# A change to a kernel

A Trainium2 kernel in raw Bass. Each change is traced through the code before it is run; then its result is given, and at the end why.

## The inputs

From the reference program:

~~~python
D_MODEL = 1024
BATCH = 1
SEQ = 1024
DEPTH = 1
DSWA_PATTERNS = ((128, 1), (512, 4), (2048, 16))
DSWA_GROUPS = 3
DSWA_HEADS = 4
DSWA_HEAD_DIM = 64
DSWA_BLOCK = 128
CONV_CH = 256
CONV_WIDTH = 31
GLA_HEADS = 4
GLA_DK = 64
GLA_DV = 128
GLA_GATE_RANK = 16
GLA_TAU = 16.0
GLA_CHUNK = 64
SB_HEADS = 4
SB_HEAD_DIM = 64
SB_BLOCK = 128
N_BRANCH = 4
D_FF = 4 * D_MODEL
NORM_EPS = 1e-6
A_QK = DSWA_GROUPS * DSWA_HEADS * DSWA_HEAD_DIM
A_OUT = DSWA_HEADS * DSWA_HEAD_DIM
C_QK = GLA_HEADS * GLA_DK
C_V = GLA_HEADS * GLA_DV
D_W = SB_HEADS * SB_HEAD_DIM
IN_SPLITS = (A_QK, A_QK, A_QK, 2 * CONV_CH, C_QK, C_QK, C_V, C_V, GLA_GATE_RANK, D_W, D_W, D_W, N_BRANCH * D_MODEL)
IN_WIDTH = sum(IN_SPLITS)
kernel_name = "hybrid_gated_parallel_mixer_block"
_drawn_inputs = setup_inputs
def setup_inputs(seed: int = 0) -> dict:
    key = jax.random.key(seed)
    ks = jax.random.split(key, 26)
    L, D = DEPTH, D_MODEL
    def nrm(k, shape, scale):
        return jax.random.normal(k, shape, jnp.float32) * scale
    def gain(k, shape):
        return 1.0 + nrm(k, shape, 0.05)
    return {
        "x": nrm(ks[0], (BATCH, SEQ, D), 1.0),
        "c": nrm(ks[1], (BATCH, D), 1.0),
        "w_ada": nrm(ks[2], (L, D, 6 * D), 0.5 * D ** -0.5),
        "b_ada": nrm(ks[3], (L, 6 * D), 0.02),
        "g_mix": gain(ks[4], (L, D)),
        "w_in": nrm(ks[5], (L, D, IN_WIDTH), D ** -0.5),
        "q_gain": gain(ks[6], (L, DSWA_HEAD_DIM)),
        "k_gain": gain(ks[7], (L, DSWA_HEAD_DIM)),
        "conv_w": nrm(ks[8], (L, CONV_WIDTH, CONV_CH), CONV_WIDTH ** -0.5),
        "conv_b": nrm(ks[9], (L, CONV_CH), 0.02),
        "conv_ln_g": gain(ks[10], (L, CONV_CH)),
        "conv_ln_b": nrm(ks[11], (L, CONV_CH), 0.02),
        "gla_w_gate": nrm(ks[12], (L, GLA_GATE_RANK, C_QK), GLA_GATE_RANK ** -0.5),
        "gla_b_gate": nrm(ks[13], (L, C_QK), 0.1),
        "gla_o_gain": gain(ks[14], (L, GLA_DV)),
        "w_br_a": nrm(ks[15], (L, A_OUT, D), A_OUT ** -0.5),
        "w_br_b": nrm(ks[16], (L, CONV_CH, D), CONV_CH ** -0.5),
        "w_br_c": nrm(ks[17], (L, C_V, D), C_V ** -0.5),
        "w_br_d": nrm(ks[18], (L, D_W, D), D_W ** -0.5),
        "w_out": nrm(ks[19], (L, D, D), D ** -0.5),
        "g_mlp": gain(ks[20], (L, D)),
        "w_up": nrm(ks[21], (L, D, D_FF), D ** -0.5),
        "w_down": nrm(ks[22], (L, D_FF, D), D_FF ** -0.5),
    }
def setup_inputs(seed=0):
    import zlib
    import numpy as np
    out = dict(_drawn_inputs(seed))
    spreads = {}
    factors = {'q_gain': 8.0,
     'k_gain': 8.0,
     'conv_b': 8.0,
     'conv_ln_g': 5.552,
     'conv_ln_b': 27.231,
     'gla_b_gate': 4.487,
     'gla_o_gain': 5.514}
    for name, (base, spread) in spreads.items():
        noise = np.random.default_rng([zlib.crc32(name.encode()), seed]).standard_normal(out[name].shape)
        drawn = base * np.exp(spread * noise) if base else spread * noise
        out[name] = __import__('jax').numpy.asarray(drawn.astype(out[name].dtype))
    for name, factor in factors.items():
        out[name] = (out[name] * factor).astype(out[name].dtype)
    return out
~~~

## The kernel

This version passes the check below. Parts that the changes do not touch are left out, as marked.

~~~python
from contextlib import ExitStack
import concourse.bass as bass
from concourse import mybir
F32 = mybir.dt.float32
F32R = mybir.dt.float32r
U8 = mybir.dt.uint8
I32 = mybir.dt.int32
ACT = mybir.ActivationFunctionType
ALU = mybir.AluOpType
AX = mybir.AxisListType
P = 128
D = 1024
S = 1024
KT = D // P
HALF = 512
# ... lines 16 to 19 left out
RANK = 16
COL_LOW = 34 * P
COL_D = COL_LOW + RANK
COL_GATES = COL_D + 6 * P
R_AQ, R_AK, R_AV, R_CONV, R_CQ, R_CK, R_CV, R_CR, R_DQ, R_DK, R_DV, R_LOW = 0, 6, 12, 18, 22, 24, 26, 30, 34, 36, 38, 40
PROJ_ROWS = 40 * P + RANK
Y_A, Y_B, Y_C, Y_D = 0, 2, 4, 8
Y_TILES = 10
Y_FIRST = [Y_A, Y_B, Y_C, Y_D, Y_TILES]
V_BADA, V_GMIX, V_GMLP, V_CB, V_LNG, V_LNB, V_BG, V_OG, V_QG, V_KG, V_C = 0, 48, 56, 64, 66, 68, 70, 72, 73, 74, 75
V_ROWS = V_C + KT
N_MOD = 48
M_SH1, M_SC1, M_GT1, M_SH2, M_SC2, M_GT2 = 0, 8, 16, 24, 32, 40
class Kernel:
    in_use = []
def sems(nc, ctx, *names):
    Kernel.in_use += [nc.alloc_semaphore(n) for n in names]
    return Kernel.in_use[-len(names):]
def recycle_semaphores(nc):
    nc.clear_and_free_semaphores(Kernel.in_use)
    Kernel.in_use = []
    nc.all_engine_barrier()
def feature_tiles(ap):
    return ap.rearrange("(t p) c -> p t c", p=P)
ADA_COLS = 2
ADA_RING = 2
# ... lines 46 to 52 stand in the diff
    AHEAD = 3
    T1, T2, T4, T3 = range(4)
    def __init__(self, nc, k, dense, ctx, at):
        KB = 1024
        self.nc, self.k, self.dense = nc, k, dense
        self.t_full = [at(f"pr_t_full{i}", kb * KB, [P, 4, HALF]) for i, kb in enumerate((102, 32, 0, 16))]
        self.t_lo = [at(f"pr_t_lo{i}", kb * KB, [P, 4, HALF], F32R) for i, kb in enumerate((102, 32, 0, 16))]
# ... lines 60 to 70 stand in the diff
        self.stored = sems(nc, ctx, *(f"pr_stored{s}" for s in range(4)))
    def block(self, rows, kh, th):
        return rows[:, 4 * kh:4 * kh + 4, th * HALF:(th + 1) * HALF]
    def weight(self, p, i):
        raw = self.raw[p % 2]
        return {self.P1: raw[:, 0:4, 0:P], self.P6: self.sums[:, 1], self.P2: raw[:, 4:8, 0:P], self.P5: self.sums[:, 0],
                self.P7: self.sums[:, 2], self.P3: self.sums[:, 3], self.P4: raw[:, 4:8, P:2 * P]}[i]
    def tokens(self, i):
        h_hi, h_lo = self.k.h_hi, self.k.h_lo
        if i in (self.P1, self.P2, self.P3):
            kh, th = {self.P1: (0, 0), self.P2: (1, 0), self.P3: (1, 1)}[i]
            return self.block(h_hi, kh, th), self.block(h_lo, kh, th)
        t = {self.P6: self.T2, self.P5: self.T1, self.P7: self.T3, self.P4: self.T4}[i]
        return self.t_hi[t], self.t_lo[t]
    def load(self, sp, p):
        if p == 0:
# ... lines 87 to 93 stand in the diff
            act.wait_ge(self.raw_in[p % 2], 16 * (p // 2 + 1))
        else:
            act.wait_ge(self.sum_step, 4 * p + {self.P5: 1, self.P6: 2, self.P7: 3, self.P3: 4}[i])
        if q >= self.RING:
            act.wait_ge(self.done, q - self.RING + 1)
        self.nc.scalar.activation(self.hi[:, q % self.RING], self.weight(p, i), ACT.Copy).then_inc(self.hi_ready, 1)
    def low(self, dve, q):
        p, i = divmod(q, self.EACH)
        dve.wait_ge(self.hi_ready, q + 1)
        self.nc.vector.tensor_tensor(self.lo[:, q % self.RING], self.weight(p, i), self.hi[:, q % self.RING].bitcast(F32), ALU.subtract).then_inc(self.lo_ready, 1)
    def sum_pair(self, dve, p, part):
        raw = self.raw[p % 2]
        a11, a12, a21, a22 = raw[:, 0:4, 0:P], raw[:, 4:8, 0:P], raw[:, 0:4, P:2 * P], raw[:, 4:8, P:2 * P]
        s1, s2, s3, s4 = (self.sums[:, s] for s in range(4))
        if part == 0:
            dve.wait_ge(self.raw_in[p % 2], 16 * (p // 2 + 1))
            if p >= 1:
                dve.wait_ge(self.lo_ready, self.EACH * (p - 1) + self.P3 + 1)
            self.nc.vector.tensor_tensor(s1, a21, a22, ALU.add).then_inc(self.sum_step, 1)
            dve.wait_ge(self.sum_step, 4 * p + 1)
            self.nc.vector.tensor_tensor(s2, s1, a11, ALU.subtract).then_inc(self.sum_step, 1)
        else:
            self.nc.vector.tensor_tensor(s3, a11, a21, ALU.subtract).then_inc(self.sum_step, 1)
            dve.wait_ge(self.sum_step, 4 * p + 2)
            self.nc.vector.tensor_tensor(s4, a12, s2, ALU.subtract).then_inc(self.sum_step, 1)
    def bank(self, open_ps, i):
        return {self.P1: self.dense.ps[:, 0, :], self.P2: self.dense.ps[:, 0, :], self.P6: self.dense.ps[:, 1, :],
                self.P5: open_ps[:, 2, :], self.P3: open_ps[:, 2, :], self.P7: open_ps[:, 3, :], self.P4: open_ps[:, 3, :]}[i]
    def product(self, pe, open_ps, q):
# ... lines 123 to 141 left out
        hi, lo = self.tokens(i)
        split_product(self.nc, self.bank(open_ps, i), self.hi[:, q % self.RING], self.lo[:, q % self.RING], hi, lo,
                      first=not again, reopened=again).then_inc(self.done, 1)
    def keep(self, act, open_ps, q):
# ... lines 146 to 155 left out
        out = {self.P1: self.x1, self.P2: self.c11, self.P5: self.x5}[i]
        self.nc.scalar.activation(out[:, :], self.bank(open_ps, i), ACT.Copy).then_inc(self.copied, 1)
    def join(self, dve, open_ps, q):
# ... lines 159 to 161 left out
        dve.wait_ge(self.done, q + 1)
        bank = self.bank(open_ps, i)
        if i == self.P6:
            dve.wait_ge(self.copied, 3 * p + 1)
            if p >= 1:
                dve.wait_ge(self.joined, 5 * p)
            self.nc.vector.tensor_tensor(self.u2[:, :], bank, self.x1[:, :], ALU.add).then_inc(self.joined, 1)
        if i == self.P7:
            dve.wait_ge(self.copied, 3 * p + 3)
            if p >= 1:
                dve.wait_ge(self.stored[3], 16 * p)
            self.nc.vector.tensor_tensor(self.c22[:, :], bank, self.x5[:, :], ALU.add).then_inc(self.joined, 1)
            dve.wait_ge(self.joined, 5 * p + 2)
            self.nc.vector.tensor_tensor(self.c22[:, :], self.c22[:, :], self.u2[:, :], ALU.add).then_inc(self.joined, 1)
        if i == self.P3:
            if p >= 1:
                dve.wait_ge(self.stored[1], 16 * p)
            self.nc.vector.tensor_tensor(self.c12[:, :], bank, self.u2[:, :], ALU.add).then_inc(self.joined, 1)
        if i == self.P4:
            if p >= 1:
                dve.wait_ge(self.stored[2], 16 * p)
            self.nc.vector.tensor_tensor(self.c21[:, :], bank, self.u2[:, :], ALU.add).then_inc(self.joined, 1)
    def store(self, sp, p, part):
        tile, half, src = ((0, 0, self.c11), (0, 1, self.c12), (1, 0, self.c21), (1, 1, self.c22))[part]
        if part == 0:
# ... lines 187 to 193 stand in the diff
    def __init__(self, nc, k, ctx, w_in):
        self.nc, self.k = nc, k
        self.w_view = w_in[0].rearrange("(t p) n -> p t n", p=P)
        self.raw = ctx.enter_context(nc.sbuf_tensor("dn_raw", [P, 2, KT, P], F32))
        self.hi = ctx.enter_context(nc.sbuf_tensor("dn_hi", [P, 2, KT, P], F32R))
        self.lo = ctx.enter_context(nc.sbuf_tensor("dn_lo", [P, 2, KT, P], F32R))
        self.out = ctx.enter_context(nc.sbuf_tensor("dn_out", [P, 2, HALF], F32))
        self.ps = ctx.enter_context(nc.psum_tensor("dn_ps", [P, 2, HALF], F32))
        self.loaded = [nc.alloc_semaphore(f"dn_loaded{s}") for s in range(self.SLOTS)]
        self.stored = [nc.alloc_semaphore(f"dn_stored{h}") for h in range(NH)]
        self.hi_ready, self.lo_ready, self.done, self.copied = (
            nc.alloc_semaphore(f"dn_{s}") for s in ("hi_ready", "lo_ready", "done", "copied"))
# ... lines 206 to 217 stand in the diff
        self.raw_x, self.hi_x, self.lo_x = raw, hi, lo
    def slot(self, j):
        return j if j < self.SLOTS else j % 2
    def before(self, j):
        return j - 4 if j < 6 else j - 2
    def at(self, own, extra, j):
        s, width = self.slot(j), self.tiles[j][1]
        return own[:, s, :, 0:width] if s < 2 else extra[:, s - 2, :, 0:width]
    def raw_at(self, j):
        return self.at(self.raw, self.raw_x if j < self.SLOTS else None, j)
    def hi_at(self, j):
        return self.at(self.hi, self.hi_x if j < self.SLOTS else None, j)
    def lo_at(self, j):
        return self.at(self.lo, self.lo_x if j < self.SLOTS else None, j)
    def load(self, sp, j):
        column, width, row = self.tiles[j]
        if j >= self.SLOTS:
            sp.wait_ge(self.lo_ready, self.before(j) + 1)
        sp.dma_start(self.raw_at(j), self.w_view[:, :, column:column + width]).then_inc(self.loaded[self.slot(j)], 16)
    def split(self, act, j):
        act.wait_ge(self.loaded[self.slot(j)], 16 if j < self.SLOTS else 16 * (j // 2))
        if j >= self.SLOTS:
            act.wait_ge(self.done, NH * (self.before(j) + 1))
        self.nc.scalar.activation(self.hi_at(j), self.raw_at(j), ACT.Copy).then_inc(self.hi_ready, 1)
    def low(self, pool, j):
# ... lines 243 to 258 left out
    def store(self, sp, j, h):
        column, width, row = self.tiles[j]
        if j < self.first_gate:
            dest = self.k.proj[row * P:row * P + width, h * HALF:(h + 1) * HALF]
# ... lines 263 to 285 left out
            self.served += 1
    def lower(self, pool, halves):
        while self.lowered < halves:
            j, h = self.first_gate + self.lowered // NH, self.lowered % NH
            if h == 0 and j + 1 < len(self.tiles):
                self.low(pool, j + 1)
            self.lowered += 1
    def move(self, sp, halves):
        while self.moved < halves:
            j, h = self.first_gate + self.moved // NH, self.moved % NH
            if h == 0 and j + 2 < len(self.tiles):
                self.load(sp, j + 2)
            self.store(sp, j, h)
            self.moved += 1
    def finish(self, sp, tiles):
        for h in range(NH):
            sp.wait_ge(self.stored[h], 16 * (tiles - self.early))
CONV_CH = 256
CONV_WIDTH = 31
def stage_front(nc, k, dense, x, c, w_ada, b_ada, g_mix, g_mlp, conv_w, conv_b, ln_g, ln_b, b_gate, o_gain, q_gain, k_gain):
    PAD = CONV_WIDTH - 1
    C = CONV_CH // P
    N_TILES = dense.first_gate
    CHUNKS = [(M_SH1 + f, M_SC1 + f) for f in range(0, KT, ADA_COLS)]
    OPEN_CHUNKS = len(CHUNKS)
    CHUNKS += [(m, m + ADA_COLS) for m in range(M_GT1, N_MOD, 2 * ADA_COLS)]
# ... lines 312 to 321 stand in the diff
        vec_rows = ctx.enter_context(nc.sbuf_tensor("vec_rows", [P, P], F32))
        convw_rows = ctx.enter_context(nc.sbuf_tensor("convw_rows", [31, 2 * P], F32))
        c_rows = ctx.enter_context(nc.sbuf_tensor("c_rows", [KT, P], F32))
        ada_sum = ctx.enter_context(nc.sbuf_tensor("ada_sum", [P, 2, 2 * ADA_COLS * P], F32))
        ss = ctx.enter_context(nc.sbuf_tensor("fr_ss", [P, S // P], F32))
        rinv_x = ctx.enter_context(nc.sbuf_tensor("fr_rinv", [P, S // P], F32))
        base = -(-nc.sbuf_base // 64) * 64
        def at(name, offset, shape, dt=F32):
            return nc.alloc_sbuf_tensor_at(name, shape, dt, offset=base + offset)
        KB = 1024
        ada = at("ada", 0, [P, ADA_RING, KT, 2, ADA_COLS * P])
        raw_x = at("dn_raw_x", 32 * KB, [P, 2, KT, P])
        hi_x = at("dn_hi_x", 40 * KB, [P, 2, KT, P], F32R)
        lo_x = at("dn_lo_x", 48 * KB, [P, 2, KT, P], F32R)
        xn = at("xn", 56 * KB, [P, KT, S])
        x_own = at("x_rows", 88 * KB, [P, X_OWN, D])
        x_lent = nc.alloc_sbuf_tensor_at("x_lent", [P, S // P - X_OWN, D], F32, offset=k.h_base + 3 * KT * S * 2)
        x_square = at("x_square", 104 * KB, [P, D])
        hf = at("hf", 100 * KB, [P, 2, S])
        acc = at("cv_acc", 56 * KB, [P, C, S])
        centred = at("cv_centred", 64 * KB, [P, C, S])
        sq = at("cv_sq", 72 * KB, [P, C, S])
        sg = at("cv_gate", 80 * KB, [P, C, S])
        padded = at("cv_padded", 88 * KB, [P, C, PAD + S])
        rinv = at("cv_rinv", 98 * KB, [P, S])
        dense.use_extra(raw_x, hi_x, lo_x)
        pairs = Pairs(nc, k, dense, ctx, at)
# ... lines 349 to 361 left out
        padding, sig_ready, gated, tapped, mean_done, centred_ready, squared, var_done, logged, rooted, normed, scaled, swished, cv_out = sems(
# ... lines 363 to 366 left out
        TT = S // P
# ... lines 368 to 389 left out
        def _(sp):
# ... lines 391 to 397 left out
                    sp.dma_start(ada[:, slot, rows, i], ada_view[:, rows, m * P:(m + ADA_COLS) * P]).then_inc(ada_in[2 * slot + part], 16)
            for tt in range(5):
                load_x(tt)
            sp.wait_ge(vec_zeroed, 1)
            for row, src in vec[vec_first:]:
                sp.dma_start(vec_rows[row:row + src.shape[0], :], src).then_inc(vec_in, 16)
            for row, src in ((V_QG, q_gain), (V_KG, k_gain)):
                for h in range(2):
                    sp.dma_start(vec_rows[row:row + 1, 64 * h:64 * h + 64], src).then_inc(vec_in, 16)
            sp.dma_start(convw_rows[:, :], conv_w[0]).then_inc(vec_in, 16)
            load_chunk(0, 0)
            load_x(5)
            load_chunk(0, 1)
            load_x(6)
            load_x(7)
            dense.load(sp, 0)
            dense.load(sp, 1)
            load_chunk(1, 0)
            dense.load(sp, 2)
            load_chunk(1, 1)
            for n in range(2, OPEN_CHUNKS):
                for part in range(2):
                    load_chunk(n, part)
            dense.load(sp, 3)
            for j in range(dense.SLOTS, N_TILES + 2):
                dense.load(sp, j)
# ... lines 424 to 430 stand in the diff
                if j - 2 >= dense.early:
                    dense.store(sp, j - 2, 0)
                    if j - 2 < N_TILES - 1:
                        dense.store(sp, j - 2, 1)
                if j == FIRST_TAIL - 1:
                    sp.wait_ge(cv_out, C)
                    sp.dma_start(feature_tiles(k.mix[Y_B * P:Y_C * P, :]), acc[:, :, :]).then_inc(k.conv_stored, 16)
                if j - 2 == FIRST_TAIL - 1:
                    for p in range(Pairs.COUNT):
                        pairs.store(sp, p, 0)
                        if p + 2 < Pairs.COUNT:
                            pairs.load(sp, p + 2)
                        for part in (3, 1, 2):
                            pairs.store(sp, p, part)
            for part in range(4):
                sp.wait_ge(pairs.stored[part], 16 * Pairs.COUNT)
        @block.gpsimd
        def _(pool):
            nc.gpsimd.memset(k.ident[:, :], 0.0)
            nc.gpsimd.memset(k.ones[:, :], 1.0)
            nc.gpsimd.memset(k.eps[:, :], EPS)
            nc.gpsimd.memset(k.reach[:, :], 1.0).then_inc(const_step, 1)
            pool.wait_ge(const_step, 1)
            nc.gpsimd.affine_select(out=k.ident[:, :], in_=k.ident[:, :], compare_op=ALU.not_equal, fill=1.0,
                                    base=0, pattern=[[-1, P]], channel_multiplier=1).then_inc(const_ready, 1)
# ... lines 456 to 460 left out
        def _(act):
# ... lines 462 to 476 left out
            for row, src in vec[0:vec_first]:
                act.dma_start(vec_rows[row:row + src.shape[0], :], src).then_inc(vec_in, 16)
# ... lines 479 to 512 left out
            for j in range(C):
# ... lines 514 to 518 left out
            for j in range(C, 2 * C):
                for h in range(NH):
                    act.wait_ge(dense.done, NH * j + h + 1)
                    src = open_bank(j, h) if j < OPENING else dense.ps[:, h, :]
                    nc.scalar.activation(sg[:, j - C, h * HALF:(h + 1) * HALF], src, ACT.Sigmoid).then_inc(dense.copied, 1)
            for j in range(2 * C, N_TILES):
                dense.copy(act, j, 0)
                if j == FIRST_TAIL - 1:
                    act.wait_ge(cv_out, C)
                    for q in range(Pairs.AHEAD):
# ... lines 529 to 532 left out
                for t in HIGH_AFTER.get(j, ()):
                    act.wait_ge(pairs.t_step, {Pairs.T1: 3, Pairs.T2: 5, Pairs.T4: 7, Pairs.T3: 9}[t])
                    nc.scalar.activation(pairs.t_hi[t][:, :, :], pairs.t_full[t][:, :, :], ACT.Copy).then_inc(pairs.t_hi_ready, 1)
                if j == FIRST_TAIL - 1:
                    act.wait_ge(k.conv_stored, 16)
                    for q in range(N_PRODUCTS):
                        if q + Pairs.AHEAD < N_PRODUCTS:
                            pairs.high(act, q + Pairs.AHEAD)
                        pairs.keep(act, open_ps, q)
                if j == SQUARE_AFTER:
                    act.wait_ge(centred_ready, C)
                    nc.scalar.activation(sq[:, :, :].rearrange(flat), centred[:, :, :].rearrange(flat), ACT.Square).then_inc(squared, 1)
                if j == VAR_AFTER:
# ... lines 546 to 550 left out
                if j == SWISH_AFTER:
                    for c in range(C):
# ... lines 553 to 555 left out
        def _(pe):
# ... lines 557 to 597 left out
            def statistic(values, done):
                for c in range(C):
                    for h in range(NH):
                        last = nc.tensor.matmul(ps_stat[:, h, :], k.ones[:, :], values[:, c, h * HALF:(h + 1) * HALF], start=(c == 0), stop=(c == C - 1))
# ... lines 602 to 612 left out
            nc.tensor.transpose(ps_v[:, 0:P], vec_rows[:, :], k.ident[:, :])
            for c2 in range(2):
                last = nc.tensor.transpose(ps_v[:, P + 32 * c2:P + 32 * c2 + 31], convw_rows[:, c2 * P:(c2 + 1) * P], k.ident[0:31, 0:31])
            last.then_inc(vec_turned, 1)
            turn(5)
            sum_chunk(0)
            turn(6)
            turn(7)
            opening(0)
            opening(1, chunk=1, after=2)
            for n in range(1, OPEN_CHUNKS - 1):
                opening(2 * n)
                opening(2 * n + 1, chunk=n + 1, after=1)
            opening(KT - 2)
            opening(KT - 1)
            for j in range(OPENING, N_TILES):
                if j == FIRST_TAIL:
                    pe.wait_ge(dense.copied, NH * j)
                    for q in range(N_PRODUCTS):
                        pairs.product(pe, open_ps, q)
                    pe.wait_ge(pairs.copied, 3 * Pairs.COUNT)
                    pe.wait_ge(pairs.joined, 5 * (Pairs.COUNT - 1) + 1)
                for h in range(NH):
                    dense.half(pe, j, h)
                if j in SUM_AFTER:
                    sum_chunk(OPEN_CHUNKS + SUM_AFTER.index(j))
# ... lines 639 to 645 stand in the diff
        def _(dve):
            def scale_rows(tt):
                dve.wait_ge(x_rooted, tt + 1)
                nc.vector.tensor_scalar(x_rows(tt), x_rows(tt), rinv_x[:, tt:tt + 1], None, ALU.mult).then_inc(x_scaled, 1)
            def take(tt):
                dve.wait_ge(turned, 2 * tt + 2)
                nc.vector.tensor_copy(xn[:, 4:8, tt * P:(tt + 1) * P], turned_view(tt, 1)).then_inc(taken_dve, 1)
            def chain(n, first=0, last=KT):
                if first == 0 and n >= 2:
                    dve.wait_ge(ada_done, n - 1)
                for kt in range(first, last):
                    if kt % PART == 0:
                        dve.wait_ge(ada_in[2 * (n % ADA_RING) + kt // PART], 32 * (n // ADA_RING + 1))
                    ck = k.cols[:, V_C + kt:V_C + kt + 1]
                    total = ada_sum[:, n % 2, :]
                    part = ada[:, n % ADA_RING, kt].rearrange("p i c -> p (i c)")
                    if kt == 0:
                        ins = nc.vector.tensor_scalar(total, part, ck, None, ALU.mult)
                    else:
                        dve.wait_ge(ada_step, n * KT + kt)
                        ins = nc.vector.scalar_tensor_tensor(out=total, in0=part, scalar=ck, in1=total, op0=ALU.mult, op1=ALU.add)
                    ins.then_inc(ada_step, 1)
            def modulation(n):
                dve.wait_ge(ada_done, n + 1)
                for m in CHUNKS[n]:
                    last = nc.vector.tensor_tensor(k.mod[:, m:m + ADA_COLS], ps_m[:, m:m + ADA_COLS], k.cols[:, V_BADA + m:V_BADA + m + ADA_COLS],
# ... lines 672 to 685 left out
            def tap(j):
                for c in range(C):
# ... lines 688 to 690 left out
                    else:
                        dve.wait_ge(tapped, C * (j - 1) + c + 1)
# ... lines 693 to 695 left out
            def difference(n):
                def high(kh, th):
                    return pairs.block(k.h_hi, kh, th).bitcast(F32)
                def low(kh, th):
                    return pairs.block(k.h_lo, kh, th).bitcast(F32)
                t1, t2, t4, t3 = (t[:, :, :] for t in pairs.t_full)
                part = pairs.t_part[:, :, :]
                out, a, b, op = {
                    1: (t1, high(0, 1), high(0, 0), ALU.subtract), 2: (part, low(0, 1), low(0, 0), ALU.subtract), 3: (t1, t1, part, ALU.add),
                    4: (t2, high(1, 1), t1, ALU.subtract), 5: (t2, t2, low(1, 1), ALU.add),
                    6: (t4, high(1, 0), t2, ALU.subtract), 7: (t4, t4, low(1, 0), ALU.add),
                    8: (t3, t2, high(0, 0), ALU.subtract), 9: (t3, t3, low(0, 0), ALU.subtract)}[n]
                if n == 1:
                    dve.wait_ge(dense.done, NH * (OPENING + 1))
                if n > 2:
                    dve.wait_ge(pairs.t_step, n - 1)
                nc.vector.tensor_tensor(out, a, b, op).then_inc(pairs.t_step, 1)
            def low_difference(t):
                dve.wait_ge(pairs.t_hi_ready, t + 1)
                nc.vector.tensor_tensor(pairs.t_lo[t][:, :, :], pairs.t_full[t][:, :, :], pairs.t_hi[t][:, :, :].bitcast(F32),
                                        ALU.subtract).then_inc(pairs.t_lo_ready, 1)
# ... lines 717 to 752 left out
            low(0)
            chain(1, 1, KT)
            low(1)
            for n in range(1, OPEN_CHUNKS):
                if n + 1 < OPEN_CHUNKS:
                    chain(n + 1, 0, 1)
                modulation(n)
                scale_columns(n)
                if n + 1 < OPEN_CHUNKS:
                    chain(n + 1, 1, 5)
                low(ADA_COLS * n)
                if n + 1 < OPEN_CHUNKS:
                    chain(n + 1, 5, 7)
                low(ADA_COLS * n + 1)
                if n + 1 < OPEN_CHUNKS:
                    chain(n + 1, 7, KT)
            dve.wait_ge(turned, 2 * TT)
            nc.vector.memset(padded[:, :, 0:PAD], 0.0).then_inc(padding, 1)
            chain(OPEN_CHUNKS)
            dve.wait_ge(dense.copied, NH * 2 * C)
            nc.vector.tensor_tensor(padded[:, :, PAD:PAD + S], padded[:, :, PAD:PAD + S], sg[:, :, :], ALU.mult).then_inc(gated, 1)
            dve.wait_ge(gated, 1)
            dve.wait_ge(padding, 1)
            for i in range(LATE):
                if i >= 1:
                    chain(OPEN_CHUNKS + i)
# ... lines 779 to 811 stand in the diff
                pairs.low(dve, q)
            dve.wait_ge(k.conv_stored, 16)
            for q in range(N_PRODUCTS):
                p, i = divmod(q, Pairs.EACH)
                if i in (3, 4) and p + 1 < Pairs.COUNT:
                    pairs.sum_pair(dve, p + 1, i - 3)
                if q + Pairs.AHEAD < N_PRODUCTS:
                    pairs.low(dve, q + Pairs.AHEAD)
                pairs.join(dve, open_ps, q)
def split_product(nc, out, w_hi, w_lo, x_hi, x_lo, first=True, last=True, reopened=False):
    tiles = w_hi.shape[1]
    for t in range(tiles):
        begin, end = first and t == 0, last and t == tiles - 1
        nc.tensor.matmul(out, w_hi[:, t, :], x_hi[:, t, :], start=begin, stop=False, skip_group_check=reopened)
        nc.tensor.matmul(out, w_hi[:, t, :], x_lo[:, t, :], start=False, stop=False, skip_group_check=reopened)
        mm = nc.tensor.matmul(out, w_lo[:, t, :], x_hi[:, t, :], start=False, stop=end, skip_group_check=reopened)
    return mm
BF = 2
NB = D_FF // (BF * P)
TT = S // P
def stage_close(nc, k, dense, w_br, x, w_out, w_up, w_down, out):
    FROM = dense.piece // 3
    HALVES = NH * (len(dense.tiles) - dense.first_gate) - FROM
    N_TILES = D // P
    M = 4 * N_TILES
    GATE_RING, LOGIT_RING = 3, 5
# ... lines 838 to 840 left out
    with ExitStack() as ctx:
        def at(name, kb, shape, dt=F32):
            return nc.alloc_sbuf_tensor_at(name, shape, dt, offset=k.h_base + kb * 1024)
# ... lines 844 to 855 left out
        raw = at("tl_raw", 64, [P, 2, KT * P])
# ... lines 857 to 860 left out
        x1 = at("tl_x1", 172, [P, TT, D])
# ... lines 862 to 866 left out
        slot_hi = [at(f"tl_slot_hi{i}", kb, [P, 4, P], F32R) for i, kb in enumerate(SLOT_KB)]
        slot_lo = [at(f"tl_slot_lo{i}", kb + 2, [P, 4, P], F32R) for i, kb in enumerate(SLOT_KB)]
        unit = [at(f"tl_unit{i}", kb, [P, 4, P]) for i, kb in enumerate((64, 66, 68, 70, 88, 90, 56, 58, 60, 62))]
        unit_sum = [at("tl_unit_sum1", 88, [P, 4, P]), at("tl_unit_sum2", 90, [P, 4, P])]
        t_hi = [at(f"tl_t_hi{i}", kb, [P, 4, HALF], F32R) for i, kb in enumerate((72, 92, 108, 140))]
        t_lo = [at(f"tl_t_lo{i}", kb, [P, 4, HALF], F32R) for i, kb in enumerate((80, 100, 132, 148))]
        t_full = [at(f"tl_t_full{i}", kb, [P, 4, HALF]) for i, kb in enumerate((80, 100, 132, 148))]
# ... lines 874 to 878 left out
        ring_hi = [at(f"tl_ring_hi{i}", kb, [P, HALF], F32R) for i, kb in enumerate(RING_KB)]
        ring_lo = [at(f"tl_ring_lo{i}", kb + 2, [P, HALF], F32R) for i, kb in enumerate(RING_KB)]
        raw_hidden = [at(f"tl_raw_hidden{i}", kb, [P, HALF]) for i, kb in enumerate((64, 66, 68))]
# ... lines 882 to 889 left out
        raw_in = sems(nc, ctx, "tl_raw_in0", "tl_raw_in1")
# ... lines 891 to 929 left out
        CELLS = [(70, "slot", (14, P4))]
        CELLS += [(kb, "up", P1) for kb in (116, 118, 120, 122, 156, 158, 160, 162)]
        CELLS += [(kb, "up", P6) for kb in (96, 98, 100, 102, 104, 106)]
        CELLS += [(kb, "up", P5) for kb in range(72, 88, 2)]
        CELLS += [(kb, "up", P7) for kb in (108, 110, 112, 114, 132, 134, 136, 138)]
        CELLS += [(kb, "slot", (15, P3)) for kb in (88, 90)]
        CELLS += [(kb, "up", P2) for kb in (124, 126, 128, 130, 164, 166, 168, 170)]
        CELLS += [(kb, "up", P3) for kb in (8, 10, 12, 14, 24, 26, 28, 30)]
        CELLS += [(kb, "up", P4) for kb in range(140, 156, 2)]
        CELLS += [(kb, "quads", 14) for kb in range(32, 40, 2)]
        CELLS += [(kb, "quads", 15) for kb in range(48, 56, 2)]
# ... lines 941 to 943 left out
        cells = [at(f"tl_cell{i}", kb, [P, HALF]) for i, (kb, kind, key) in enumerate(CELLS)]
# ... lines 945 to 956 left out
        def row(rows, t):
# ... lines 958 to 960 left out
        def raw_at(t):
            return raw_rest[t - REST][:, :] if t >= REST else raw[:, t % 2, :]
        def wait_raw(eng, t):
            if t >= REST:
                eng.wait_ge(rest_in[t - REST], 16)
            else:
                eng.wait_ge(raw_in[t % 2], 16 * (t // 2 + 1))
# ... lines 968 to 1032 left out
        def _(sp):
# ... lines 1034 to 1059 left out
            def load(t):
                if 2 <= t < REST:
                    sp.wait_ge(lo_ready, t - 1)
                sp.dma_start(raw_at(t), w_out[0, t * P:(t + 1) * P, :]).then_inc(rest_in[t - REST] if t >= REST else raw_in[t % 2], 16)
# ... lines 1064 to 1105 left out
            def wait_cell_free(i):
                kb, kind, key = CELLS[i]
# ... lines 1108 to 1114 left out
            def load_cell(i):
# ... lines 1116 to 1119 left out
                row, column = (2 * t + w // 2) * P, w % 2 * HALF
                sp.dma_start(cells[i][:, :], w_down[0, row:row + P, column:column + HALF]).then_inc(down_in[i % 8], 16)
# ... lines 1122 to 1128 left out
            def store_out(n):
                tt, c = STORED[n]
                sp.wait_ge(summed, n + 1)
                sp.dma_start(out[0, tt * P:(tt + 1) * P, c * HALF:(c + 1) * HALF], x1[:, tt, c * HALF:(c + 1) * HALF]).then_inc(out_stored, 16)
            def load_x(tt):
                sp.dma_start(x1[:, tt], x[0, tt * P:(tt + 1) * P, :]).then_inc(x_in[tt], 16)
# ... lines 1135 to 1209 left out
        def _(act):
# ... lines 1211 to 1221 left out
            def split(t):
# ... lines 1223 to 1226 left out
                nc.scalar.activation(row(row_hi, t), raw_at(t), ACT.Copy).then_inc(hi_ready, 1)
# ... lines 1228 to 1248 left out
            def norm(tt):
# ... lines 1250 to 1252 left out
                nc.scalar.activation(scaled_tokens(tt)[:, :], x1[:, tt], ACT.Square, accum_out=ss[:, tt:tt + 1]).then_inc(squared, 1)
# ... lines 1254 to 1418 left out
        def _(pe):
# ... lines 1420 to 1439 left out
            def out_tile(tt, c, t0, t1):
                slot = tt % 2
                for t in range(t0, t1):
                    cols = slice(c * HALF, (c + 1) * HALF)
                    last = split_product(nc, pair(slot)[:, c, :], mj_hi[:, slot, t:t + 1, :], mj_lo[:, slot, t:t + 1, :],
                                         row(row_hi, t)[:, cols].unsqueeze(1), row(row_lo, t)[:, cols].unsqueeze(1),
# ... lines 1446 to 1574 left out
        def _(dve):
# ... lines 1576 to 1591 left out
            def low_row(t):
                dve.wait_ge(hi_ready, t + 1)
                nc.vector.tensor_tensor(row(row_lo, t), raw_at(t), row(row_hi, t).bitcast(F32), ALU.subtract).then_inc(lo_ready, 1)
# ... lines 1595 to 1631 left out
            def evict(tt):
                dve.wait_ge(x_in[tt], 16)
                for c in range(NH):
                    cols = slice(c * HALF, (c + 1) * HALF)
                    dve.wait_ge(out_done, NH * tt + c + 1)
                    nc.vector.tensor_tensor(x1[:, tt, cols], x1[:, tt, cols], pair(tt % 2)[:, c, :], ALU.add).then_inc(evicted, 1)
            def scale_tokens(tt):
                dve.wait_ge(rooted, tt + 1)
                nc.vector.tensor_scalar(scaled_tokens(tt)[:, :], x1[:, tt], rinv[:, tt:tt + 1], None, ALU.mult).then_inc(normed, 1)
# ... lines 1641 to 1649 left out
            def difference(n):
                b_of = {11: (0, 0), 12: (1, 0), 21: (0, 1), 22: (1, 1)}
                def high(q):
                    return tokens_of(h_hi, *b_of[q]).bitcast(F32)
                def low(q):
                    return tokens_of(h_lo, *b_of[q]).bitcast(F32)
                t1, t2, t3, t4 = (t[:, :, :] for t in t_full)
                if n > 2:
                    dve.wait_ge(t_step, n - 1)
                if n == 1:
                    dve.wait_ge(h_lo_ready, TT)
                    dve.wait_ge(out_done, NH * TT)
                    nc.vector.tensor_tensor(t1, high(12), high(11), ALU.subtract).then_inc(t_step, 1)
                elif n == 2:
                    nc.vector.tensor_tensor(t2, low(12), low(11), ALU.subtract).then_inc(t_step, 1)
                elif n == 3:
                    nc.vector.tensor_tensor(t1, t1, t2, ALU.add).then_inc(t_step, 1)
                elif n == 4:
                    nc.vector.tensor_tensor(t2, high(22), t1, ALU.subtract).then_inc(t_step, 1)
                elif n == 5:
                    nc.vector.tensor_tensor(t2, t2, low(22), ALU.add).then_inc(t_step, 1)
                elif n == 6:
                    nc.vector.tensor_tensor(t3, t2, high(11), ALU.subtract).then_inc(t_step, 1)
                elif n == 7:
                    nc.vector.tensor_tensor(t3, t3, low(11), ALU.subtract).then_inc(t_step, 1)
                elif n == 8:
                    nc.vector.tensor_tensor(t4, high(21), t2, ALU.subtract).then_inc(t_step, 1)
                else:
                    nc.vector.tensor_tensor(t4, t4, low(21), ALU.add).then_inc(t_step, 1)
            def low_difference(i):
                dve.wait_ge(t_hi_ready, i + 1)
                nc.vector.tensor_tensor(t_lo[i][:, :, :], t_full[i][:, :, :], t_hi[i][:, :, :].bitcast(F32), ALU.subtract).then_inc(t_lo_ready, 1)
            def combine(b, n):
                u2 = first_product[b % 2][:, :]
                own = square[b % 2]
                if n == 1:
                    dve.wait_ge(up_done, up_count(b, P6))
                    dve.wait_ge(taken, nth(b))
                    nc.vector.tensor_tensor(u2, u2, bank_of(b, 1), ALU.add).then_inc(combined[0], 1)
                elif n == 2:
# ... lines 1690 to 1693 left out
                    nc.vector.tensor_tensor(own[:, 1, 1, :], u2, bank_of(b, 3), ALU.add).then_inc(combined[1], 1)
# ... lines 1695 to 1697 left out
                elif n == 4:
                    dve.wait_ge(up_done, up_count(b, P3))
                    nc.vector.tensor_tensor(own[:, 0, 1, :], u2, bank_of(b, 2), ALU.add).then_inc(combined[3], 1)
                else:
                    dve.wait_ge(up_done, up_count(b, P4))
                    nc.vector.tensor_tensor(own[:, 1, 0, :], u2, bank_of(b, 3), ALU.add).then_inc(combined[4], 1)
# ... lines 1704 to 1751 left out
            def evict_down(i, tt, part):
                rows = [x1[:, tt + 4 * h, c * HALF:(c + 1) * HALF] for h, c in ((0, 0), (0, 1), (1, 0), (1, 1))]
# ... lines 1754 to 1851 left out
            for n in (1, 2, 3):
                difference(n)
            for kh in range(2):
                low_slot("plain", 1, (0, kh))
            for n in (4, 5):
                difference(n)
            for kh in range(2):
                low_slot("plain", 1, (1, kh))
            low_difference(0)
            difference(6)
            difference(7)
            difference(8)
            low_difference(1)
# ... lines 1865 to 1868 left out
            low_difference(2)
            sum_units(PLAIN, 4)
            difference(9)
# ... lines 1872 to 1876 left out
            low_difference(3)
# ... lines 1878 to 1939 left out
ROW = A_HEADS * E + 2 * A_HEADS
# ... lines 1941 to 1957 left out
def stage_window(nc, k, dense):
# ... lines 1959 to 1966 left out
        return sum(1 for at in PIECE_AT if at < n)
    ROWS = 6
    TT = S // P
# ... lines 1970 to 1976 left out
    with ExitStack() as ctx:
        base = -(-nc.sbuf_base // 64) * 64
        def at(name, kb, shape, dt=F32):
            return nc.alloc_sbuf_tensor_at(name, shape, dt, offset=base + int(kb * 1024))
# ... lines 1981 to 2033 left out
        def _(sp):
            def load_v(i):
                row = (R_AV + 2 * (2 - i)) * P
                if i >= 2:
                    sp.wait_ge(turned, 4 * (i - 1))
                sp.dma_start(vT[i % 2][:, :, :], feature_tiles(k.proj[row:row + 2 * P, :])).then_inc(v_in[i], 16)
            def load_qk(m):
                g, which = PAIRS_IN[m]
                row = ((R_AK if which else R_AQ) + 2 * g) * P
                first = tile_of(g, which, 0)
                sp.dma_start(qk[:, first:first + 2, :], feature_tiles(k.proj[row:row + 2 * P, :])).then_inc(qk_in[m], 16)
            def load_part(i):
                for s in range(ROWS):
                    sp.wait_ge(stored[s], 16 * len([n for n in range(8 * (i + 1)) if n % ROWS == s]))
                sp.dma_start(part[:, i], k.window[i].rearrange("(t p) c -> p t c", p=P)).then_inc(part_in, 16)
# ... lines 2049 to 2056 left out
            for n, (g, u) in enumerate(UNITS):
# ... lines 2058 to 2062 left out
                if n < LAST:
                    sp.wait_ge(o_copied, n + 1)
                    sp.wait_ge(exped, A_HEADS * (n + 1))
                    tokens = k.window[2 - g].rearrange("(m r) c -> r m c", r=UNIT_STEP[g])
# ... lines 2067 to 2077 left out
        def _(act):
# ... lines 2079 to 2091 left out
            for t in range(len(TILES)):
                dense.serve(act, FROM + halves_by(t))
                act.wait_ge(summed, t + 1)
                sums = ps_n[t % 2][:, :, :].rearrange("p h c -> p (h c)")
                nc.scalar.activation(sums, sums, ACT.Ln, scale=1.0 / E, bias=k.eps[:, 0:1]).then_inc(logged, 1)
                act.wait_ge(logged, t + 1)
                nc.scalar.activation(sums, sums, ACT.Exp, scale=-0.5).then_inc(rooted, 1)
# ... lines 2099 to 2120 left out
        def _(pe):
            def sums(t):
# ... lines 2123 to 2187 left out
            for t in range(len(TILES)):
# ... lines 2189 to 2192 left out
                sums(t)
# ... lines 2194 to 2208 left out
        def _(dve):
# ... lines 2210 to 2257 left out
            def norm(t):
                g, which, j = TILES[t]
                dve.wait_ge(rooted, t + 1)
                row = V_KG if which else V_QG
                tile = qk[:, tile_of(g, which, j), :]
                nc.vector.scalar_tensor_tensor(out=tile, in0=tile, scalar=k.cols[:, row:row + 1], in1=ps_n[t % 2][:, :, :].rearrange("p h c -> p (h c)"),
# ... lines 2264 to 2347 left out
def stage_gla(nc, k, w_gate, dense):
# ... lines 2349 to 2353 left out
    with ExitStack() as ctx:
# ... lines 2355 to 2357 left out
        def at(name, kb, shape, dt=F32):
            return nc.alloc_sbuf_tensor_at(name, shape, dt, offset=base + kb * 1024)
# ... lines 2360 to 2412 left out
        def _(sp):
            sp.wait_ge(k.stick_stored, 16)
            dense.finish(sp, dense.first_gate - dense.tail)
# ... lines 2416 to 2418 left out
            sp.dma_start(q[:, :, :], feature_tiles(k.proj[R_CQ * P:(R_CQ + 2) * P, :])).then_inc(qk_in, 16)
# ... lines 2420 to 2427 left out
            for m, row in enumerate((R_AQ + 4, R_AK + 4, R_AQ + 2, R_AK + 2)):
                first = (8, 10, 4, 6)[m]
                sp.dma_start(k.window_qk[:, first:first + 2, :], feature_tiles(k.proj[row * P:(row + 2) * P, :])).then_inc(k.qk_in[m], 16)
# ... lines 2431 to 2465 left out
        def _(pe):
# ... lines 2467 to 2521 left out
            def sums(h):
# ... lines 2523 to 2556 left out
            for h in range(GLA_HEADS):
                dense.pieces(pe, 2)
                sums(h)
# ... lines 2560 to 2711 left out
def stage_stick(nc, k, dense):
# ... lines 2713 to 2715 left out
    with ExitStack() as ctx:
# ... lines 2717 to 2762 left out
        def _(sp):
# ... lines 2764 to 2766 left out
            sp.dma_start(qk[:, :, :], feature_tiles(k.proj[R_DQ * P:(R_DQ + 4) * P, :])).then_inc(q_loaded, 16)
# ... lines 2768 to 2772 left out
        def _(pe):
# ... lines 2774 to 2795 left out
            def sums(n):
# ... lines 2797 to 2825 left out
            for n in range(N + LAG):
# ... lines 2827 to 2832 left out
                if 2 <= n < N + 2:
                    sums(n - 2)
# ... lines 2835 to 2950 left out
def build(nc, a, out):
# ... lines 2952 to 2955 left out
    k.window = nc.dram_tensor("window", (2, S, ROW), F32, kind="Internal").ap()
# ... lines 2957 to 2959 left out
    with ExitStack() as ctx:
        def sb(name, shape, dt=F32):
            return ctx.enter_context(nc.sbuf_tensor(name, shape, dt))
# ... lines 2963 to 3007 left out
~~~

## The check

Each version is built for the chip and then run in the instruction-level simulator with its race detector on. The run must end, and the outputs must be finite and agree with the reference within bounds. A version can fail by a data race, a semaphore race, a deadlock, NaN or inf, wrong values, a read of memory that it has not written, or a refusal by the build. The simulator fills memory that was never written with NaN and refuses most reads of bytes that still belong to an earlier tile. The race detector takes semaphore waits and drains, with what follows from them, as order. Queue order serves between TensorE's matmuls and transposes, except in the row-tile case below; on another engine it does not order a compute instruction's write after an earlier compute instruction's read, whatever the distance. It also counts as data races, when nothing orders them, two engines on one PSUM bank and 32-partition quadrant, reads included; two matmuls from different row tiles of one tiling mode into one bank and quadrant; and two Pool instructions in which different Q7 cores both read or both write the same 16 partitions, the cores being counted from each operand's start partition. A wait on an engine's compute instruction covers its earlier compute instructions. Most reads of SBUF or PSUM bytes last written under another tensor's name are refused, padding included.

## Change 1, to the kernel above

~~~diff
--- before.py
+++ after.py
@@ -46,7 +46,8 @@
 X_OWN = 4
 OPENING = 3
 class Pairs:
-    COUNT = 8
+    COUNT = 10
+    FIRST = [0, 2, 4, 6, 8, 10, 12, 14, 30, 32]
     P1, P6, P2, P5, P7, P3, P4 = range(7)
     EACH = 7
     RING = 4
@@ -60,11 +61,11 @@
         self.t_hi = [at(f"pr_t_hi{i}", kb * KB, [P, 4, HALF], F32R) for i, kb in enumerate((110, 40, 8, 24))]
         self.t_part = at("pr_t_part", 48 * KB, [P, 4, HALF])
         self.raw = [at(f"pr_raw{i}", kb * KB, [P, KT, 2 * P]) for i, kb in enumerate((48, 80))]
-        self.sums = at("pr_sums", 88 * KB, [P, 4, 4, P])
-        self.hi = at("pr_hi", 64 * KB, [P, self.RING, 4, P], F32R)
+        self.sums = at("pr_sums", 64 * KB, [P, 4, 4, P])
+        self.hi = at("pr_hi", 88 * KB, [P, self.RING, 4, P], F32R)
         self.lo = at("pr_lo", 72 * KB, [P, self.RING, 4, P], F32R)
-        self.x1, self.x5, self.u2, self.c11 = (at(f"pr_{n}", kb * KB, [P, HALF]) for n, kb in zip(("x1", "x5", "u2", "c11"), (56, 58, 60, 62)))
-        self.c22, self.c12, self.c21 = (at(f"pr_{n}", kb * KB, [P, HALF]) for n, kb in zip(("c22", "c12", "c21"), (96, 98, 100)))
+        self.x1, self.x5, self.u2, self.c11 = (at(f"pr_{n}", kb * KB, [P, HALF]) for n, kb in zip(("x1", "x5", "u2", "c11"), (96, 98, 100, 56)))
+        self.c22, self.c12, self.c21 = (at(f"pr_{n}", kb * KB, [P, HALF]) for n, kb in zip(("c22", "c12", "c21"), (58, 60, 62)))
         self.raw_in = sems(nc, ctx, "pr_raw_in0", "pr_raw_in1")
         self.t_step, self.t_hi_ready, self.t_lo_ready, self.sum_step, self.hi_ready, self.lo_ready, self.done, self.copied, self.joined = sems(
             nc, ctx, *(f"pr_{s}" for s in ("t_step", "t_hi_ready", "t_lo_ready", "sum_step", "hi_ready", "lo_ready", "done", "copied", "joined")))
@@ -87,7 +88,7 @@
             sp.wait_ge(self.t_step, 3)
         elif p >= 2:
             sp.wait_ge(self.lo_ready, self.EACH * (p - 1))
-        sp.dma_start(self.raw[p % 2][:, :, :], self.dense.w_view[:, :, 2 * p * P:(2 * p + 2) * P]).then_inc(self.raw_in[p % 2], 16)
+        sp.dma_start(self.raw[p % 2][:, :, :], self.dense.w_view[:, :, self.FIRST[p] * P:(self.FIRST[p] + 2) * P]).then_inc(self.raw_in[p % 2], 16)
     def high(self, act, q):
         p, i = divmod(q, self.EACH)
         if i in (self.P1, self.P2, self.P4):
@@ -187,7 +188,7 @@
             sp.wait_ge(self.copied, 3 * p + 2)
         else:
             sp.wait_ge(self.joined, 5 * p + {3: 3, 1: 4, 2: 5}[part])
-        row = (2 * p + tile) * P
+        row = (self.FIRST[p] + tile) * P
         sp.dma_start(self.k.proj[row:row + P, half * HALF:(half + 1) * HALF], src[:, :]).then_inc(self.stored[part], 16)
 class Dense:
     SLOTS = 4
@@ -206,12 +207,12 @@
         conv = [(t * P, P, t) for t in range(R_CONV, R_CONV + 4)]
         stick = [(COL_D + t * P, P, R_DQ + t) for t in range(6)]
         low = [(COL_LOW, RANK, R_LOW)]
-        linear = [(t * P, P, t) for t in range(R_CQ, R_DQ)]
-        window = [(t * P, P, t) for t in range(2 * Pairs.COUNT, R_CONV)]
+        linear = [(t * P, P, t) for t in range(R_CQ, Pairs.FIRST[8])]
+        window = [(t * P, P, t) for t in range(Pairs.FIRST[7] + 2, R_CONV)]
         gates = [(COL_GATES + i * D + n * P, P, None) for n in range(D // P) for i in range(4)]
         self.tiles = conv + stick + low + linear + window + gates
         self.early = len(conv)
-        self.tail = len(window)
+        self.tail = 1
         self.first_gate = len(self.tiles) - len(gates)
         self.piece, self.served, self.lowered, self.moved = 0, 0, 0, 0
     def use_extra(self, raw, hi, lo):
@@ -312,10 +313,10 @@
     LATE = len(CHUNKS) - OPEN_CHUNKS
     PART = KT // 2
     TAPS_EACH = 5
-    MEAN_AFTER, SQUARE_AFTER, VAR_AFTER, SWISH_AFTER = 15, 16, 18, 19
+    MEAN_AFTER, SQUARE_AFTER, VAR_AFTER, SWISH_AFTER = 15, 15, 16, 17
     LOAD_AT = (4, 5, 7, 9, 10, 12, 14, 15)
     SUM_AFTER = (5, 6, 8, 10, 11, 13, 15, 17)
-    HIGH_AFTER = {16: (Pairs.T1,), 17: (Pairs.T2, Pairs.T4), 18: (Pairs.T3,)}
+    HIGH_AFTER = {16: (Pairs.T1, Pairs.T2), 18: (Pairs.T4, Pairs.T3)}
     FIRST_TAIL = N_TILES - dense.tail
     N_PRODUCTS = Pairs.COUNT * Pairs.EACH
     with ExitStack() as ctx:
@@ -424,7 +425,7 @@
                 if j in LOAD_AT:
                     for part in range(2):
                         load_chunk(OPEN_CHUNKS + LOAD_AT.index(j), part)
-                if j == 19:
+                if j == FIRST_TAIL - 2:
                     pairs.load(sp, 0)
                     sp.wait_ge(gated, 1)
                     pairs.load(sp, 1)
@@ -639,7 +640,7 @@
                 if j == MEAN_AFTER:
                     pe.wait_ge(tapped, C * CONV_WIDTH)
                     statistic(acc, mean_done)
-                if j == VAR_AFTER - 1:
+                if j == VAR_AFTER:
                     pe.wait_ge(squared, 1)
                     statistic(sq, var_done)
         @block.vector
@@ -779,33 +780,33 @@
                     modulation(OPEN_CHUNKS + i - 1)
                 for j in range(TAPS_EACH * i, min(TAPS_EACH * (i + 1), CONV_WIDTH)):
                     tap(j)
-            for n in range(1, 4):
-                difference(n)
             dve.wait_ge(mean_done, 1)
             for c in range(C):
                 nc.vector.scalar_tensor_tensor(out=centred[:, c, :], in0=ps_stat.rearrange("p h c -> p (h c)"), scalar=-1.0 / CONV_CH,
                                                in1=acc[:, c, :], op0=ALU.mult, op1=ALU.add).then_inc(centred_ready, 1)
-            for n in range(4, 6):
-                difference(n)
-            low_difference(Pairs.T1)
-            for n in range(6, 10):
+            for n in range(1, 6):
                 difference(n)
             modulation(OPEN_CHUNKS + LATE - 1)
-            low_difference(Pairs.T2)
-            low_difference(Pairs.T4)
+            low_difference(Pairs.T1)
+            for n in range(6, 9):
+                difference(n)
             dve.wait_ge(rooted, 1)
             for c in range(C):
                 dve.wait_ge(centred_ready, c + 1)
                 nc.vector.tensor_tensor(acc[:, c, :], centred[:, c, :], rinv[:, :], ALU.mult).then_inc(normed, 1)
-            low_difference(Pairs.T3)
             dve.wait_ge(squared, 1)
             for c in range(C):
                 dve.wait_ge(normed, c + 1)
                 nc.vector.tensor_scalar(centred[:, c, :], acc[:, c, :], k.cols[:, V_LNG + c:V_LNG + c + 1],
                                         k.cols[:, V_LNB + c:V_LNB + c + 1], ALU.mult, ALU.add).then_inc(scaled, 1)
+            low_difference(Pairs.T2)
+            difference(9)
             for c in range(C):
                 dve.wait_ge(swished, c + 1)
                 nc.vector.tensor_tensor(acc[:, c, :], centred[:, c, :], sq[:, c, :], ALU.mult).then_inc(cv_out, 1)
+            low_difference(Pairs.T4)
+            low_difference(Pairs.T3)
+            dve.wait_ge(cv_out, C)
             for part in range(2):
                 pairs.sum_pair(dve, 0, part)
             for q in range(Pairs.AHEAD):
~~~

### Trace

1. Hunks in order.
 - `COUNT` goes from 8 to 10, and `FIRST` adds columns 30..33.
 - `sums` moves to 64-72 KB and `hi` to 88-96. x1/x5/u2 move to 96/98/100, c11 to 56, c22/c12/c21 to 58/60/62.
 - `load` and `store` index through `FIRST`.
 - `linear` shrinks to 22..29, `window` stays at 16, 17, and `tail` becomes 1.
 - `SQUARE_AFTER`, `VAR_AFTER`, `SWISH_AFTER` and `HIGH_AFTER` move.
 - SP issues the first pair loads at `j == FIRST_TAIL - 2`.
 - PE's variance statistic comes after `VAR_AFTER`.
 - DVE's differences and low parts are reordered, and `dve.wait_ge(cv_out, C)` is added.

2. Coverage of `proj`. Tiles are conv 0-3, stick 4-9, low 10, linear 11-18 (rows 22..29) and window 19, 20 (rows 16, 17). So `first_gate` = 21 and FIRST_TAIL = 20. Pairs write rows 0..15 and 30..33, so every row from 0 to 39 and the rank rows has one writer. Pair 8 loads 30*P..32*P and pair 9 loads 32*P..34*P, which ends at COL_LOW. The old `first_gate` was 25; 21 is odd too, so `slot(j)` of the gate tiles keeps its parity.

3. `tail` = 1 and `finish`. Does the GLA stage wait for too much? `dense.finish(sp, 20)` asks 16*(20-4) = 256 on each half. The front stores tiles 4..19 on both halves, 16 each, plus half 0 of tile 20. Half 1 never needs the left-out store of tile 20 for this wait. The GLA loads shown read rows 2-5, 8-11, 22, 23, and its R_CR rows come from pairs, whose four `stored` are waited to 160 at the end of the front. Rows 16, 17 are the window stage's; their load and the wait in front of it are left out.

4. `sums` at 64-72 lies on `centred`. The last readers are ACT's swish and DVE's final multiply. `sum_pair(dve, 0, 0)` writes there on DVE, where queue order would not cover the write after read. The added `dve.wait_ge(cv_out, C)` needs both multiplies complete, and each multiply waited on `swished`. The same wait covers `lo` on `sq` (72-80).

5. `hi` at 88-96 lies on `padded`, which is 2*1054*4 = 8432 bytes and ends at about 96.23 KB. ACT writes `hi` only after `act.wait_ge(cv_out, C)`, and the cv_out instructions come after all the taps on DVE. x1 at 96-98 is written by ACT still later. x5 at 98-100 and u2 at 100-102 lie on `rinv` (98-102). `rinv` is last read by the `normed` multiplies, which precede cv_out; ACT and DVE both wait cv_out. T1 begins at 102, so u2 stops exactly before it.

6. c11, c22, c12, c21 at 56-64 lie on `acc` (exactly 8 KB), which SP is still sending to `k.mix`. ACT waits `k.conv_stored` before `keep`, and DVE waits it before the first `join`. Their fills and sums before that wait write only 88-96, 64-72 and 72-80. This closes.

7. Pair raw loads. At j = 18 SP runs `pairs.load(sp, 0)` after t_step 3. raw0 (48-56) lies on `t_part`, last read by difference 3, and on lo_x, whose PE reads precede difference 1 through `dense.done` 8. raw1 (80-88) lies on `sg`, read by the `gated` multiply, which is waited. Can t_step 3 be blocked by SP? Differences now follow mean_done, which needs PE tile 15 and taps, and loads to tile 18 are already issued. It cannot.

8. Conv chain by hand.
 - PE after tile 15: sum_chunk, then mean.
 - DVE: centred to 2, then differences 1-5.
 - ACT at 15: waits centred_ready 2 and squares.
 - PE after tile 16: waits squared 1 and gives var_done.
 - ACT at 16: T1 at t_step 3, T2 at 5, then the variance part (left out in detail).
 - DVE's `modulation(OPEN_CHUNKS + LATE - 1)` = chunk 11 needs PE's sum after tile 17. Does tile 17 need something behind this DVE wait? Tile 16's copies on ACT stand before the T1/T2 waits, and those need only t_step 5, already issued. The var wait needs PE tile 16 alone. The position of ACT's splits is in left-out lines.
 - DVE then runs low T1, differences 6-8, normed and scaled. ACT at 17 swishes. DVE runs low T2, difference 9, cv_out.
 - ACT at 18 waits t_step 7 and 9, both issued before cv_out. No cycle appears.

9. In-place T buffers. low T1 overwrites t1, read by difference 4; difference 5 had waited t_step 4. low T2 overwrites t2, read by difference 8 under its old name. `dve.wait_ge(normed, c + 1)` stands between, and normed instructions were issued after difference 8, so it is covered. Difference 9 reads only t3 and h_lo. T4 at 0-8 and T3 at 16-24 lie on ada slots 0 and 1; the modulation wait on ada_done 12 is past every chain. low T4 and T3 wait t_hi_ready 3 and 4, matching the ACT order T1, T2, T4, T3.

10. Conv reuse of `acc` and `centred`. normed writes acc after the waited centred_ready and mean_done. scaled writes centred after `squared` and `normed`. Swish overwrites sq after rooted, which implies var_done, hence PE's reads. Each is closed by a named wait.

11. SP near the end. j = 19 stores tile 17 and then waits cv_out, which depends on ACT only to j = 17. If ACT's copy of tile 19 needs tile 18's store, issued by SP at j = 20, that comes once cv_out is 2, from DVE alone by then. j = 21 stores tile 19, then the pairs. PE waits `copied` 40 before products, and ACT can supply it. `load(22)` asks lo_ready 21, tile 20's low part; Pool's loop is left out.

12. Pair counts with 10. PE waits copied 30 and joined 46. joined 46 is P6 of pair 9, the last read of dense bank 1. `load` of p = 9 waits lo_ready 56, all of pairs 0..7, so raw1 is free. Per-pair waits scale with p. PSUM: `ps_stat` and `ps_m` are last read before cv_out, and products need `hi` written after it, so no bank meets two engines there.

13. Weighing. No printed line gives a fault. The riskiest new access is `sums` over `centred`, and `dve.wait_ge(cv_out, C)` closes it. What remains is left-out lines that might hold a literal tied to the old tile count, and slightly more rounding in rows 30..33. The forecast is a pass.

Verdict before the run: it passes the check (chance of passing: 83 in 100).

### Result

The version passed the check. It also gave the right result on a Trainium2 chip.

## Why change 1 passed

A near version read memory that it had not written, or went out of bounds:

~~~text
RuntimeError: Attempt to read data for sbuf tensor pr_t_full1_65 (id: 46) accessed memory that's potentially conflicting with
  - pr_t_lo1_69 (line 331, 
~~~

From that version to this one:

~~~diff
--- before.py
+++ after.py
@@ -789,5 +789,6 @@
             modulation(OPEN_CHUNKS + LATE - 1)
             low_difference(Pairs.T1)
-            low_difference(Pairs.T2)
+            for n in range(6, 9):
+                difference(n)
             dve.wait_ge(rooted, 1)
             for c in range(C):
@@ -799,6 +800,6 @@
                 nc.vector.tensor_scalar(centred[:, c, :], acc[:, c, :], k.cols[:, V_LNG + c:V_LNG + c + 1],
                                         k.cols[:, V_LNB + c:V_LNB + c + 1], ALU.mult, ALU.add).then_inc(scaled, 1)
-            for n in range(6, 10):
-                difference(n)
+            low_difference(Pairs.T2)
+            difference(9)
             for c in range(C):
                 dve.wait_ge(swished, c + 1)
~~~

`t_full` and `t_lo` share offsets: T2's pair both sit at `32` KB. `low_difference(Pairs.T2)` therefore replaces the full difference with its low part, under another tensor's name. Differences 6 and 8 read `t2`: 6 is `(t4, high(1, 0), t2, ALU.subtract)` and 8 is `(t3, t2, high(0, 0), ALU.subtract)`. Both must come before that overwrite.

Here `for n in range(6, 9)` runs before `dve.wait_ge(rooted, 1)`, and `low_difference(Pairs.T2)` follows the `scaled` writes. Those waited `dve.wait_ge(normed, c + 1)` on instructions issued after difference 8. A wait on an engine's compute instruction covers its earlier compute instructions, so the overwrite is ordered too. Difference 9 reads only `t3` and `low(0, 0)`, so it may follow.

The near version ran `low_difference(Pairs.T2)` right after `low_difference(Pairs.T1)` and differences 6 to 9 later. Its message names a read of `pr_t_full1` over bytes of `pr_t_lo1`; difference 6 is likely the reader, being the first to take `t2` after the overwrite. The layout is in the code; the refusal of bytes last written under another name is the stated check. On a chip that order would leave low parts where the full T2 is wanted (not run).

The trace in hindsight. The forecast was right. Step 9 decided it: it placed low T2 after difference 8 "under its old name", closed the overwrite with `dve.wait_ge(normed, c + 1)`, and noted that difference 9 does not read T2. One sentence of step 2 is false: by the printed loop, rows 18 to 21 have no writer in `proj`, because `if j - 2 >= dense.early:` skips the stores of the four conv tiles, as step 3's own count of tiles 4..19 implies. The change leaves that as it was, so the forecast does not suffer. The pass settles the doubt over a left-out literal tied to the old tile count, and shows that rows 30 to 33 stay within the bound. Steps 3, 8 and 11 left parts open on left-out lines: the wait ahead of the load of rows 16 and 17, the place of ACT's splits, and Pool's loop. The simulator pass covers their order there, and the chip run gave the right result.

To carry over. When in-place hi/lo splits are reordered among the steps of a difference chain, list each later reader of the full tile and check that all of them come before the low part that shares its bytes, with a wait covering the last one.
